# A change to a kernel

A Trainium2 kernel in raw Bass. Each change is traced through the code before it is run; then its result is given, and at the end why.

## The inputs

From the reference program:

~~~python
D_MODEL = 1024
BATCH = 1
SEQ = 2048
DEPTH = 1
POOL_WIDTH = 256
POOL_GROUPS = 4
POOL_WINDOWS = (2, 4, 8, 16)
POOL_GROUP_DIM = POOL_WIDTH // POOL_GROUPS
HGRN_HEADS = 4
HGRN_DK = 64
HGRN_DV = 64
HGRN_WIDTH = HGRN_HEADS * HGRN_DV
HGRN_CHUNK = 64
MIN_F = 1e-20
CONV_WIDTH = 256
CONV_K = 3
DIFF_HEADS = 4
DIFF_DH = 64
DIFF_WIDTH = DIFF_HEADS * 2 * DIFF_DH
Q_BLOCK = 128
N_BRANCH = 4
EPS = 1e-6
NEG = -1e30
IN_SPLITS = (
    POOL_WIDTH, POOL_WIDTH,
    HGRN_HEADS * HGRN_DK, HGRN_HEADS * HGRN_DK, HGRN_WIDTH, HGRN_WIDTH,
    CONV_WIDTH, CONV_WIDTH, CONV_WIDTH, CONV_WIDTH,
    DIFF_WIDTH, DIFF_WIDTH, DIFF_WIDTH, DIFF_WIDTH,
    N_BRANCH * D_MODEL,
)
D_IN = sum(IN_SPLITS)
IN_OFFSETS = tuple(int(v) for v in np.cumsum(IN_SPLITS)[:-1])
kernel_name = "hybrid_pool_hgrn2_conv_diffattn_block"
_drawn_inputs = setup_inputs
def setup_inputs(seed: int = 0) -> dict:
    key = jax.random.key(seed)
    ks = jax.random.split(key, 20)
    def nrm(k, shape, s):
        return jax.random.normal(k, shape, jnp.float32) * s
    D = D_MODEL
    return {
        "x": nrm(ks[0], (BATCH, SEQ, D), 1.0),
        "c": nrm(ks[1], (BATCH, D), 1.0),
        "w_ada": nrm(ks[2], (DEPTH, D, 3 * D), 0.5 * D ** -0.5),
        "b_ada": nrm(ks[3], (DEPTH, 3 * D), 0.02),
        "g_pre": 1.0 + nrm(ks[4], (DEPTH, D), 0.1),
        "g_post": 1.0 + nrm(ks[5], (DEPTH, D), 0.1),
        "w_in": nrm(ks[6], (DEPTH, D, D_IN), D ** -0.5),
        "pool_w": nrm(ks[7], (DEPTH, POOL_GROUPS, POOL_GROUP_DIM, POOL_GROUP_DIM), POOL_GROUP_DIM ** -0.5),
        "pool_scale": 1.0 + nrm(ks[8], (DEPTH, POOL_WIDTH), 0.1),
        "hgrn_lb": nrm(ks[9], (DEPTH, HGRN_HEADS * HGRN_DK), 1.0),
        "hgrn_norm": 1.0 + nrm(ks[10], (DEPTH, HGRN_DV), 0.1),
        "conv_w": nrm(ks[11], (DEPTH, CONV_K, CONV_WIDTH), CONV_K ** -0.5),
        "diff_lam": nrm(ks[12], (DEPTH, 4, DIFF_DH), 0.1),
        "diff_norm": 1.0 + nrm(ks[13], (DEPTH, 2 * DIFF_DH), 0.1),
        "w_merge_pool": nrm(ks[14], (DEPTH, POOL_WIDTH, D), POOL_WIDTH ** -0.5),
        "w_merge_hgrn": nrm(ks[15], (DEPTH, HGRN_WIDTH, D), HGRN_WIDTH ** -0.5),
        "w_merge_conv": nrm(ks[16], (DEPTH, CONV_WIDTH, D), CONV_WIDTH ** -0.5),
        "w_merge_diff": nrm(ks[17], (DEPTH, DIFF_WIDTH, D), DIFF_WIDTH ** -0.5),
        "w_out": nrm(ks[18], (DEPTH, D, D), D ** -0.5),
    }
def setup_inputs(seed=0):
    import zlib
    import numpy as np
    out = dict(_drawn_inputs(seed))
    spreads = {}
    factors = {'pool_scale': 4.326, 'hgrn_norm': 3.684, 'diff_lam': 8.0, 'diff_norm': 4.211}
    for name, (base, spread) in spreads.items():
        noise = np.random.default_rng([zlib.crc32(name.encode()), seed]).standard_normal(out[name].shape)
        drawn = base * np.exp(spread * noise) if base else spread * noise
        out[name] = __import__('jax').numpy.asarray(drawn.astype(out[name].dtype))
    for name, factor in factors.items():
        out[name] = (out[name] * factor).astype(out[name].dtype)
    return out
~~~

## The kernel

This version passes the check below. Parts that the changes do not touch are left out, as marked.

~~~python
import numpy as np
import concourse.bass as bass
from concourse import mybir
from contextlib import ExitStack
F32 = mybir.dt.float32
F32R = mybir.dt.float32r
U8 = mybir.dt.uint8
ACT = mybir.ActivationFunctionType
ALU = mybir.AluOpType
AX = mybir.AxisListType
P = 128
D = 1024
T = 2048
KD = D // P
KH = KD // 2
TG = 512
# ... lines 17 to 19 left out
MIX_TILES = 36
GATE_TILES = D_IN // P - MIX_TILES
LOCAL_TILES = 20
# ... lines 23 to 33 left out
HALVES = 2
TH = T // HALVES
PAIR_COLS = (24, 20, 28, 30, 32, 34, 26, 22) + (4, 6, 8, 0, 2, 10, 12, 14, 16, 18) + tuple(range(36, 68, 2))
NU = len(PAIR_COLS)
UNITS = HALVES * NU
PER = 7
PRODUCTS = PER * UNITS
REMADE = range(2, 6)
# ... lines 42 to 56 stand in the diff
def column(u):
    return PAIR_COLS[u % NU]
def made(n):
    return n < KEPT or n // PER - NU in REMADE
def stored(n):
    return n < KEPT and n // PER not in REMADE
# ... lines 63 to 67 left out
    return sum(stored(m) or not made(m) for m in range(n % RING, n, RING))
def kind(u):
    col = column(u)
    if col >= MIX_TILES or col < LOCAL_TILES:
        return "plain"
    return {20: "q", 24: "k", 28: "v", 32: "gate"}[col - col % 4]
def where(u, b):
    return column(u) + b // 2, TH * (u // NU) + TG * (b in (1, 2))
class Counts:
    def __init__(self):
        self.o_free, self.hb_free, self.index = {}, {}, {}
        self.low_index, self.turn_index = {}, {}
        o, hb, last = [0] * 4, [0] * 2, [None] * 4
# ... lines 81 to 87 stand in the diff
                    self.index[u, b] = p
                    self.hb_free[p] = hb[p % 2], low
                if what in ("plain", "gate", "k", "q"):
                    o[b] += 16
                    last[b] = ("stored", o[b])
# ... lines 93 to 110 left out
def trunk(nc, x, c, w_ada, b_ada, g_pre, g_post, w_in, consts, diff_lam, diff_norm, hgrn_lb, hgrn_norm, conv_w, pool_w, pool_scale,
          hT, wS, post_d, qB, kT, vT, gS, pT, gT, yT, w_merge, wmP):
    with ExitStack() as ctx:
        def sem(name):
            return ctx.enter_context(nc.semaphore(name))
        def tensors(stack, tag):
            return lambda name, shape, dt=F32: stack.enter_context(nc.sbuf_tensor(tag + name, shape, dt))
# ... lines 118 to 128 stand in the diff
        w_both = [sb(f"w_both{j}", [P, 2, KH, P], F32R) for j in range(RING)]
        w_hi, w_lo = [b[:, 0, :, :] for b in w_both], [b[:, 1, :, :] for b in w_both]
# ... lines 131 to 133 left out
        S = sb("S", [P, 2, P])
# ... lines 135 to 143 left out
        gb = [ctx.enter_context(nc.psum_tensor(f"gb{j}", [P, TG], F32)) for j in range(2)]
        with ExitStack() as first:
            sb, ps = tensors(first, "A_"), banks(first, "A_")
            x_all = sb("x_all", [P, 8, D])
            ada_acc = sb("ada_acc", [P, 2 * D])
            h11, h21 = sb("h11", [P, KH, TG]), sb("h21", [P, KH, TG])
            square = sb("square", [P, D])
            col_rows = sb("col_rows", [4 * KD, P])
            c_sig, c_act = sb("c_sig", [P, KD]), sb("c_act", [P, KD])
            g_col, b_col = sb("g_col", [P, KD]), sb("b_col", [P, 2 * KD])
            mod, sc1, gs = sb("mod", [P, 2 * KD]), sb("sc1", [P, KD]), sb("gs", [P, KD])
# ... lines 155 to 158 left out
            all_ones, ones = sb("all_ones", [P, P]), sb("ones", [P, 1])
            tp = [ps(f"tp{j}", [P, TG]) for j in range(5)]
            vb = ps("vb", [P, KH, P])
            tp.append(vb[:, :, :].rearrange("p k t -> p (k t)"))
            turned_cols = gb[1][:, COLS:COLS + 4 * KD]
# ... lines 164 to 171 stand in the diff
            sb, ps = tensors(second, "C_"), banks(second, "C_")
            PROBS = 6
            prob = [sb(f"prob{j}", [P, 2, TG]) for j in range(PROBS)]
            at = [sb(f"at{j}", [P, 4, P]) for j in range(2)]
            ks = sb("ks", [P, 2, T], F32R)
            v_tok = sb("v_tok", [P, NT, P])
            QT = 3
# ... lines 179 to 194 left out
        with ExitStack() as third:
# ... lines 196 to 206 left out
            X, QX = sb("X", [P, 2, NL, P]), sb("QX", [P, 2, NL, P])
# ... lines 208 to 226 left out
        s_made, whi, wlo = sem("s_made"), sem("w_hi_ready"), sem("w_lo_ready")
        w_kept = [sem(f"w_kept{j}") for j in range(RING)]
        product_done, copied, summed = sem("product_done"), sem("copied"), sem("summed")
        o_stored, hb_stored = [sem(f"o_stored{b}") for b in range(4)], [sem(f"hb_stored{j}") for j in range(2)]
        out_hi, out_lo, turned_v, copied_v = sem("out_hi"), sem("out_lo"), sem("turned_v"), sem("copied_v")
        h_hi_ready, h_lo_ready = sem("h_hi_ready"), sem("h_lo_ready")
        stage_loaded = [sem(f"stage_loaded{j}") for j in range(STAGES)]
        dchain, achain, pchain = sem("dchain"), sem("achain"), sem("pchain")
# ... lines 235 to 261 left out
        ada_in, ada_used, mod_summed = [sem_a(f"ada_in{j}") for j in range(KD)], sem_a("ada_used"), sem_a("mod_summed")
        mod_ready = sem_a("mod_ready")
        x_in = [sem_a(f"x_in{t}") for t in range(8)]
        squared, rooted, inverted, xn_ready = (sem_a(n) for n in ("squared", "rooted", "inverted", "xn_ready"))
        turned, h_by_v, h_by_a = sem_a("turned"), sem_a("h_by_vector"), sem_a("h_by_scalar")
        t1_made, t2_made, t3_made, t4_made = (sem_a(n) for n in ("t1_made", "t2_made", "t3_made", "t4_made"))
        h11_stored, h21_stored, h_stored = sem_a("h11_stored"), sem_a("h21_stored"), sem_a("h_stored")
# ... lines 269 to 271 left out
        def evicted(half, q):
# ... lines 273 to 286 stand in the diff
            return h_lo_ready, hi_count(half, j, kk)
# ... lines 288 to 290 left out
        ada_v = w_ada.rearrange("a (k p) n -> p (a k) n", p=P)
# ... lines 292 to 305 left out
        for half, (at0, span) in enumerate(ATTENTION):
# ... lines 307 to 312 left out
        def piece(half, s, lag=0):
# ... lines 314 to 342 left out
        def _(sp):
# ... lines 344 to 349 left out
            def load_w2(u):
                v = in_order(u)
                if v >= 2:
                    sp.wait_ge(wlo, PER * (v - 1))
                sp.dma_start(w2[v % 2][:, :, :], w_v[:, KH:KD, column(u) * P:(column(u) + 2) * P]).then_inc(w2_loaded[v % 2], 16)
            def output_made(u, b):
# ... lines 356 to 362 stand in the diff
                to = pT[col, :, t:t + TG] if col < LOCAL_TILES else gT[(col - MIX_TILES) % KD, t // TG, :, (col - MIX_TILES) // KD, :]
                sp.dma_start(to, o[b][:, :]).then_inc(o_stored[b], 16)
            def store_split(u, b):
                col, t = where(u, b)
                x = COUNTS.index[u, b] % 2
# ... lines 368 to 373 left out
                else:
                    to = qB[col - 20, t // P:t // P + 4].rearrange("b l m d t -> l (m d) b t")
# ... lines 376 to 389 left out
            def unit_of(half, col):
                return half * NU + PAIR_COLS.index(col - col % 2)
            def load_x(half, t):
# ... lines 393 to 399 stand in the diff
                else:
                    sp.wait_ge(mod_summed, 2)
                sp.dma_start(row_in, ada_v[:, k, 2 * D:3 * D]).then_inc(row_loaded, 16)
            def split_done(half, j, kk):
                sp.wait_ge(h_hi_ready, hi_count(half, j, kk))
                sp.wait_ge(*lo_count(half, j, kk))
# ... lines 406 to 538 left out
            sp.dma_start(col_rows[KD:3 * KD, :], b_ada[:, 0:2 * D].rearrange("a (k p) -> (a k) p", p=P)).then_inc(first_in, 16)
            sp.dma_start(col_rows[3 * KD:4 * KD, :], g_pre.rearrange("a (k p) -> (a k) p", p=P)).then_inc(first_in, 16)
# ... lines 541 to 559 stand in the diff
                         diff_lam.rearrange("a l d -> a (l d)").to_broadcast([P, 4 * DH])).then_inc(consts_in, 16)
# ... lines 561 to 567 left out
            sp.dma_start(pool_sc[:, :], pool_scale.rearrange("a (n p) -> p (a n)", p=P), allow_slow_non_contiguous=True).then_inc(consts_in, 16)
# ... lines 569 to 575 stand in the diff
                u, j = divmod(n, PER)
                if stored(n + LEAD - 1):
                    store_weights(n + LEAD - 1)
                if j == 1 and made(PER * (u + 1)):
# ... lines 580 to 589 stand in the diff
                        split_done(0, jj, 1)
                if PREP <= n < PREP + 8:
                    load_x(1, n - PREP)
                for kk in range(2):
                    if n == PREP + 14 + kk:
                        sp.wait_ge(*evicted(1, 2 * kk + 1))
# ... lines 596 to 672 left out
            sp.sem_clear(packed)
# ... lines 674 to 685 stand in the diff
        def _(pool):
            tt = nc.gpsimd.tensor_tensor
            chain = [0]
            def link(ins):
                chain[0] += 1
                ins.then_inc(pchain, 1)
# ... lines 692 to 698 stand in the diff
                pool.wait_ge(s_made, 4 * u + 1)
                tt(w1[:, :, P:2 * P], w1[:, :, P:2 * P], w2[u % 2][:, :, P:2 * P], ALU.add).then_inc(s_made, 1)
            def sum_s2(u):
                pool.wait_ge(s_made, 4 * u + 2)
# ... lines 703 to 710 stand in the diff
                    pool.wait_ge(cf_ready, i + 1)
# ... lines 712 to 792 left out
        def _(act):
            a = nc.scalar.activation
            chain = [0]
            def link(ins):
                chain[0] += 1
# ... lines 798 to 804 stand in the diff
                    if ring_uses(n):
                        act.wait_ge(w_kept[n % RING], 16 * ring_uses(n))
# ... lines 807 to 813 left out
            def load_weights(n):
                act.wait_ge(product_done, n - RING + 1)
                if stored(n - RING):
                    act.wait_ge(w_kept[n % RING], 16 * ring_uses(n))
                act.dma_start(w_both[n % RING][:, :, :, :].bitcast(F32).rearrange("p l k c -> p (l k c)"), wS[n - KEPT]).then_inc(w_kept[n % RING], 16)
            def output_free(u, b):
                if COUNTS.o_free[u, b] is not None:
# ... lines 821 to 839 stand in the diff
                    act.wait_ge(hb_stored[COUNTS.index[u, b] % 2], stored)
                if low:
                    act.wait_ge(out_lo, low)
            def out_high(u, b):
                x = COUNTS.index[u, b] % 2
# ... lines 845 to 851 left out
            def copy_v(u, b):
# ... lines 853 to 855 left out
                a(hb[x][:, :], vb[:, :, :].rearrange("p b e -> p (b e)"), ACT.Copy).then_inc(copied_v, 1)
            def root_x(half, t):
# ... lines 858 to 860 left out
                act.wait_ge(squared, y + 1)
# ... lines 862 to 875 stand in the diff
            def high_change(j, kk):
                if kk == 0:
                    act.wait_ge(product_done, PER * (NU - 1) + j + 1)
                act.wait_ge(stage_loaded[(2 * j + kk) % STAGES], 16 * ((2 * j + kk) // STAGES + 1))
                a(parts(h_hi[j], kk), stage[(2 * j + kk) % STAGES], ACT.Copy).then_inc(h_hi_ready, 1)
# ... lines 881 to 968 left out
            def tokens(i):
# ... lines 970 to 972 left out
                a(tok[:, :, :], b6[:, :, :], ACT.Copy).then_inc(tok_ready, 1)
            act.wait_ge(cols_turned, 1)
            a(c_sig[:, :], turned_cols[:, 0:KD], ACT.Sigmoid).then_inc(c_ready, 1)
# ... lines 976 to 1018 stand in the diff
                                copy_v(v, b)
# ... lines 1020 to 1088 left out
        def _(dve):
            tt, ts, stt = nc.vector.tensor_tensor, nc.vector.tensor_scalar, nc.vector.scalar_tensor_tensor
# ... lines 1091 to 1095 left out
            def low(n):
# ... lines 1097 to 1109 stand in the diff
                    dve.wait_ge(o_stored[b] if what == "stored" else turned_v, value)
            def out_low(u, b):
                x = COUNTS.index[u, b] % 2
                dve.wait_ge(out_hi, COUNTS.low_index[u, b] + 1)
                if kind(u) == "gate":
# ... lines 1115 to 1120 left out
            def norm_x(half, t):
                y = 8 * half + t
                dve.wait_ge(rooted, y + 1)
                nc.vector.reciprocal(rstd_x[:, y:y + 1], rt[:, y:y + 1]).then_inc(inverted, 1)
                dve.wait_ge(inverted, y + 1)
# ... lines 1126 to 1152 stand in the diff
                else:
                    dve.wait_ge(*lo_count(0, 1, 1))
                tt(parts(h21, kk), parts(h21, kk), parts(t2, kk), ALU.subtract).then_inc(t4_made, 1)
            def low_h(j, kk, half, src):
                dve.wait_ge(h_hi_ready, hi_count(half, j, kk))
                tt(parts(h_lo[j], kk), src, parts(h_hi[j], kk).bitcast(F32), ALU.subtract).then_inc(h_lo_ready, 1)
# ... lines 1159 to 1313 left out
            def finish(i):
# ... lines 1315 to 1320 left out
                stt(yh[:, :, :], rs[:, :, :], norm_h[:, :], sgate[i % 2][:, :, :], ALU.mult, ALU.mult).then_inc(fin_done, 1)
# ... lines 1322 to 1324 left out
            link(tt(c_act[:, :], turned_cols[:, 0:KD], c_sig[:, :], ALU.mult))
# ... lines 1326 to 1343 stand in the diff
                dve.wait_ge(mod_summed, m + 1)
# ... lines 1345 to 1396 stand in the diff
                    lv = lam_in[:, :, :].rearrange("p (a b) d -> p a b d", b=2)
                    link(tt(lam_p[:, :, :], lv[:, :, 0, :], lv[:, :, 1, :], ALU.mult))
                    nc.vector.tensor_reduce(lam_s[:, :], lam_p[:, :, :], AX.X, ALU.add).then_inc(lam_summed, 1)
                    tt(lb_x[:, :], lb_x[:, :], lb_x[:, :], ALU.subtract).then_inc(lb_sub, 1)
                    link(ts(norm_d[:, :], norm_d[:, :], 1.0 - LAM_INIT, None, ALU.mult))
# ... lines 1402 to 1496 left out
        def _(pe):
# ... lines 1498 to 1513 stand in the diff
                    else:
                        pe.wait_ge(w_kept[n % RING], 16 * (ring_uses(n) + 1))
# ... lines 1516 to 1522 stand in the diff
                    mm(to, hi[:, k, :], h_lo[j][:, k, :], start=False, stop=False, skip_group_check=True)
                    last = mm(to, lo[:, k, :], h_hi[j][:, k, :], start=False, stop=(k == KH - 1), skip_group_check=True)
                if part:
                    last.then_inc(product_done, 1)
            def turn_x(half, q):
                g, k = divmod(q, 8)
                pe.wait_ge(xn_ready, 8 * half + 4 * g + 4)
                if last_in_bank(half, q):
                    pe.wait_ge(*evicted(*last_in_bank(half, q)))
# ... lines 1532 to 1544 stand in the diff
                pe.wait_ge(row_used, KD)
                pe.wait_ge(*evicted(1, 15))
                pe.wait_ge(*evicted(1, 11))
                for half in range(2):
                    last = mm(tp[half][:, :], all_ones[:, :], row[:, half * TG:(half + 1) * TG], start=True, stop=True)
                last.then_inc(row_summed, 1)
            def output_made(u, b):
# ... lines 1552 to 1558 stand in the diff
                    pe.wait_ge(copied_v, v_turns[0])
# ... lines 1560 to 1563 left out
                for y in range(4):
                    last = nc.tensor.transpose(vb[:, y, :], o[b][:, y * P:(y + 1) * P], ident[:, :])
                last.then_inc(turned_v, 1)
                v_turns[0] += 1
            def scores(z):
# ... lines 1569 to 1576 left out
                for m in range(2):
# ... lines 1578 to 1580 left out
                    bank = sc[q % 3]
                    mm(bank[:, 0:w], qt[i % QT][:, 0, m, :], ks[:, m, p * TG:p * TG + w], start=True, stop=False)
                    last = mm(bank[:, 0:w], qt[i % QT][:, 1, m, :], ks[:, m, p * TG:p * TG + w], start=False, stop=True)
                    if z == begin[i]:
                        last = mm(bank[:, w - P:w], ident_r[:, :], causal_r[:, :], start=False, stop=True,
                                  skip_group_check=True)
# ... lines 1587 to 1628 left out
            def rounds(i, r):
# ... lines 1630 to 1639 left out
                for y in range(4):
                    level = 4 * (r % 2) + y
                    for h in range(2):
# ... lines 1643 to 1646 left out
                        else:
                            last = mm(score[r % 2][:, h, y, :], k_s[i % 2][rows_h, t, :], q_s[i % 2][rows_h, t, :], start=True, stop=True)
                last.then_inc(r_done, 1)
            def outputs(i):
# ... lines 1651 to 1659 left out
                for t in range(2):
                    mm(b6[:, t, :], S[:, t, :], qe[:, t, :], start=True, stop=False, skip_group_check=True)
                    for h in range(2):
                        mm(b6[64 * h:64 * h + 64, t, :], tok[:, t, 64 * h:64 * h + 64], AT[:, t, h, :], start=False, stop=True,
                           skip_group_check=True)
                for t in range(2):
                    mm(b6[:, 2 + t, :], pool_bd[:, t, :], win[:, t, :], start=True, stop=True, skip_group_check=True)
                for t in range(2):
                    last = mm(b7[:, t, :], tok[:, 2 + t, :], tok[:, t, :], start=True, stop=True)
# ... lines 1669 to 1673 left out
            def transposes(i):
# ... lines 1675 to 1678 left out
                for t in range(2):
                    nc.tensor.transpose(b6[:, t, :], in3[i % 2][:, 4 + t, :], ident[:, :])
                    last = nc.tensor.transpose(b6[:, 2 + t, :], kt[:, t, :], ident[:, :])
# ... lines 1682 to 1693 stand in the diff
                        product(n, part)
                    if (n, part) in att_at:
# ... lines 1696 to 1707 stand in the diff
                if n == PREP + 28:
# ... lines 1709 to 1722 left out
def merge_and_output(nc, x, wmP, w_out, gT, yT, post_d, out):
    with ExitStack() as ctx:
        def sb(name, shape, dt=F32):
            return ctx.enter_context(nc.sbuf_tensor("D_" + name, shape, dt))
        def sem(name):
            return ctx.enter_context(nc.semaphore("D_" + name))
        GB = 4
# ... lines 1730 to 1740 left out
        gate = [sb(f"gate{j}", [P, 4, TG]) for j in range(GB)]
# ... lines 1742 to 1870 left out
            def low(n, d):
                dve.wait_ge(m_hi_ready, n + 1)
                tt(m_lo[:, d, :], gate[d % GB][:, 0, :], m_hi[:, d, :].bitcast(F32), ALU.subtract).then_inc(m_lo_ready, 1)
# ... lines 1874 to 2048 left out
def hybrid_trunk(nc, A, consts, out):
    pT = nc.dram_tensor("pT_scratch", [LOCAL_TILES, P, T], F32).ap()
    gT = nc.dram_tensor("gT_scratch", [KD, NG, P, GATE_TILES // KD, TG], F32).ap()
    yT = nc.dram_tensor("yT_scratch", [NG, P, YC, TG], F32).ap()
    qB = nc.dram_tensor("qB_scratch", [HEADS, NT, 2, 2, DH, P], F32).ap()
# ... lines 2054 to 2056 left out
    wS = nc.dram_tensor("wS_scratch", [KEPT, P, 2 * KH * P], F32).ap()
# ... lines 2058 to 2081 left out
~~~

## The check

Each version is built for the chip and then run in the instruction-level simulator with its race detector on. The run must end, and the outputs must be finite and agree with the reference within bounds. A version can fail by a data race, a semaphore race, a deadlock, NaN or inf, wrong values, a read of memory that it has not written, or a refusal by the build. The simulator fills memory that was never written with NaN and refuses most reads of bytes that still belong to an earlier tile. The race detector takes semaphore waits and drains, with what follows from them, as order. Queue order serves between TensorE's matmuls and transposes, except in the row-tile case below; on another engine it does not order a compute instruction's write after an earlier compute instruction's read, whatever the distance. It also counts as data races, when nothing orders them, two engines on one PSUM bank and 32-partition quadrant, reads included; two matmuls from different row tiles of one tiling mode into one bank and quadrant; and two Pool instructions in which different Q7 cores both read or both write the same 16 partitions, the cores being counted from each operand's start partition. A wait on an engine's compute instruction covers its earlier compute instructions. Most reads of SBUF or PSUM bytes last written under another tensor's name are refused, padding included.

## Change 1, to the kernel above

~~~diff
--- before.py
+++ after.py
@@ -42,15 +42,39 @@
 KEPT = PER * NU
 SLOTS = PRODUCTS + 10
 LEAD, RING = 3, 4
-FIRST_ORDER = (0, 1, 2, 3, 5, 4, 6)
-TURN_BANK = ((0, 1, 2, 3, 4, 5, 0, 1, 2, 3, 2, 3, 4, 0, 1, 2), tuple(q % 5 for q in range(16)))
-WHOLE = 4
+FIRST_ORDER = (0, 3, 2, 5, 1, 4, 6)
+TURN_ORDER = ((0, 1, 2, 3, 8, 9, 10, 11, 4, 5, 6, 7, 12, 13, 14, 15), tuple(range(16)))
+TURN_BANK = ((0, 1, 2, 3, 2, 3, 4, 5, 4, 5, 0, 1, 0, 1, 0, 1), tuple(q % 5 for q in range(16)))
 COLS = 64
-ADA_GROUPS = (((4, 5), (6, 7)), ((4, 5, 6), (7,)))
-EVICT_V = ((4, 5), (0, 1, 2, 3, 8, 9, 10, 11))
-EVICT_A = ((0, 1, 2, 3, 8, 9, 10, 11, 6, 7, 12, 13, 14, 15), (4, 5, 6, 7, 12, 13, 14, 15))
+ADA_GROUPS = ((0, 1), (2, 3), (4, 5, 6), (7,))
+EVICT_V = ((1, 3, 9, 11, 13, 15), (0, 1, 2, 3, 8, 9, 10, 11))
+EVICT_A = ((0, 2, 8, 10, 12, 14, 4, 5, 6, 7), (4, 5, 6, 7, 12, 13, 14, 15))
 OUT_SLOT = {0: 3, 2: 6, 1: 7, 3: 8}
+FIRST_OUT = {0: 5, 1: 6, 2: 7, 3: 8}
 COPIED, SUMMED = (0, 2, 3, 6), (1, 4, 5)
+SUM_OF = {0: 1, 2: 4, 1: 5}
+def job(n):
+    u, j = divmod(n, PER)
+    return (u, FIRST_ORDER[j]) if u == 0 else (u, j)
+def place(u, j):
+    return FIRST_ORDER.index(j) if u == 0 else j
+def bank(n):
+    u, j = job(n)
+    return j % 2 if u == 0 else n % 2
+def bank_before(n):
+    same = [m for m in range(max(0, n - PER), n) if bank(m) == bank(n)]
+    return same[-1] if same else None
+def copied_at(u, j):
+    return 4 * u + 1 + sum(place(u, i) < place(u, j) for i in COPIED)
+def summed_at(u, j):
+    return 3 * u + 1 + sum(place(u, i) < place(u, j) for i in SUMMED)
+def out_slots(u):
+    return FIRST_OUT if u == 0 else OUT_SLOT
+def out_unit(n, b):
+    for u in (0, (n - OUT_SLOT[b]) // PER):
+        if 0 <= u < UNITS and PER * u + out_slots(u)[b] == n:
+            return u
+    return None
 ATTENTION = ((50, 60), (284, 71))
 BEGIN = (40, 270)
 MIX_BASE = [130 + 12 * i for i in range(8)] + [372 + 25 * i // 2 for i in range(8)]
@@ -81,7 +105,7 @@
         self.o_total, self.hb_total, self.low_total = {}, {}, {}
         p = low = turned = 0
         for u in range(UNITS):
-            for b in OUT_SLOT:
+            for b in out_slots(u):
                 self.o_free[u, b] = last[b]
                 what = kind(u)
                 if what != "plain":
@@ -118,11 +142,11 @@
         def banks(stack, tag):
             return lambda name, shape: stack.enter_context(nc.psum_tensor(tag + name, shape, F32))
         sb = tensors(ctx, "")
-        h_hi, h_lo = [sb("h_hi0", [P, KH, TG], F32R)], [sb("h_lo0", [P, KH, TG], F32R)]
+        h_hi, h_lo = ({j: sb(f"{name}{j}", [P, KH, TG], F32R) for j in FIRST_ORDER[0:2]} for name in ("h_hi", "h_lo"))
         with ExitStack() as zero:
             ada = [zero.enter_context(nc.sbuf_tensor(f"A_ada{k}", [P, 2 * D], F32)) for k in range(KD)]
-        h_hi += [sb(f"h_hi{j}", [P, KH, TG], F32R) for j in range(1, PER)]
-        h_lo += [sb(f"h_lo{j}", [P, KH, TG], F32R) for j in range(1, PER)]
+        for j in FIRST_ORDER[2:]:
+            h_hi[j], h_lo[j] = sb(f"h_hi{j}", [P, KH, TG], F32R), sb(f"h_lo{j}", [P, KH, TG], F32R)
         w1 = sb("w1", [P, KH, 2 * P])
         w2 = [sb(f"w2_{j}", [P, KH, 2 * P]) for j in range(2)]
         s2, s3 = sb("s2", [P, KH, P]), sb("s3", [P, KH, P])
@@ -164,8 +188,9 @@
             xt = [x_all[:, t, :] for t in range(8)]
             quarter = lambda ap: ap.rearrange("p (k t) -> p k t", t=TG)
             two = lambda a: quarter(x_all[:, a:a + 2, :].rearrange("p a n -> p (a n)"))
-            h12, h22, t2 = two(0), two(2), two(4)
-            operand = (h11, h21, t2, h11, h12, h22, h21)
+            h22, t2 = two(2), two(4)
+            quarters = ((h11, two(0), h21, h22), (h11, h21, two(0), h22))
+            operand = [(a, b, t2, a, c, d, b) for a, b, c, d in quarters]
             row_in, row = ada_acc[:, 0:D], ada_acc[:, D:2 * D]
             rows = [x_all[:, 6 + t, :] for t in range(2)]
         with ExitStack() as second:
@@ -273,14 +298,19 @@
             if q in EVICT_V[half]:
                 return h_by_v, half * len(EVICT_V[0]) + EVICT_V[half].index(q) + 1
             return h_by_a, half * len(EVICT_A[0]) + EVICT_A[half].index(q) + 1
-        def rows_of_h(q):
-            return (h11, h21, h12, h22)[q // 4][:, q % 4, :]
+        def rows_of_h(half, q):
+            return quarters[half][q // 4][:, q % 4, :]
+        def turned_at(half, q):
+            return 16 * half + TURN_ORDER[half].index(q) + 1
         def last_in_bank(half, q):
-            turns = [(m, r) for m in range(half + 1) for r in range(q if m == half else 16)]
+            turns = [(m, r) for m in range(half + 1) for r in TURN_ORDER[m]]
+            turns = turns[:turns.index((half, q))]
             same = [(m, r) for m, r in turns if TURN_BANK[m][r] == TURN_BANK[half][q]]
             return same[-1] if same else None
         def ada_half(ap, m):
             return ap.rearrange("p (s c) -> p s c", s=2)[:, :, m * TG:(m + 1) * TG]
+        def ada_group(k):
+            return [k in ks for ks in ADA_GROUPS].index(True)
         def hi_count(half, j, kk):
             return 2 * (PER * half + (j if half else FIRST_ORDER.index(j))) + kk + 1
         def lo_count(half, j, kk):
@@ -356,7 +386,7 @@
                 if b == 3:
                     sp.wait_ge(copied, 4 * u + 4)
                 else:
-                    sp.wait_ge(summed, 3 * u + {0: 1, 2: 2, 1: 3}[b])
+                    sp.wait_ge(summed, summed_at(u, SUM_OF[b]))
             def store_plain(u, b):
                 col, t = where(u, b)
                 output_made(u, b)
@@ -393,7 +423,7 @@
                 sp.dma_start(xt[t], x[0, half * TH + t * P:half * TH + (t + 1) * P, :]).then_inc(x_in[t], 16)
             def store_operand(j, kk):
                 sp.dma_start(hT[j, :, kk * 2 * TG:(kk + 1) * 2 * TG],
-                             operand[j][:, 2 * kk:2 * kk + 2, :].rearrange("p k t -> p (k t)")).then_inc({0: h11_stored, 1: h21_stored}.get(j, h_stored), 16)
+                             operand[1][j][:, 2 * kk:2 * kk + 2, :].rearrange("p k t -> p (k t)")).then_inc({0: h11_stored, 1: h21_stored}.get(j, h_stored), 16)
             def load_row(k):
                 if k:
                     sp.wait_ge(row_used, k)
@@ -541,19 +571,17 @@
             sp.dma_start(ident[:, :], consts["ident"]).then_inc(first_in, 16)
             for t in range(4):
                 load_x(0, t)
-            def load_ada(k):
-                sp.dma_start(ada[k][:, :], ada_v[:, k, 0:2 * D]).then_inc(ada_in[k], 16)
             def load_ada_half(m, k):
-                group = [k in ks for ks in ADA_GROUPS[m]].index(True)
-                sp.dma_start(ada_half(ada[k], m), ada_half(ada_v[:, k, 0:2 * D], m)).then_inc(ada_in[WHOLE + 2 * m + group], 16)
-            for k in range(WHOLE):
-                load_ada(k)
-                load_x(0, 4 + k)
-            for k in range(WHOLE, KD):
+                sp.dma_start(ada_half(ada[k], m), ada_half(ada_v[:, k, 0:2 * D], m)).then_inc(ada_in[4 * m + ada_group(k)], 16)
+            for k in range(KD):
                 load_ada_half(0, k)
+                if k in (1, 3, 4, 5):
+                    load_x(0, 4 + (1, 3, 4, 5).index(k))
             load_w1(0)
+            for k in range(2):
+                load_ada_half(1, k)
             load_w2(0)
-            for k in range(WHOLE, KD):
+            for k in range(2, KD):
                 load_ada_half(1, k)
             load_w2(1)
             sp.dma_start(lam_in[:, :, :].rearrange("p a d -> p (a d)"),
@@ -569,7 +597,7 @@
             sp.dma_start(inv_count[:, :], consts["inv_count"]).then_inc(consts_in, 16)
             def store_weights(n):
                 sp.wait_ge(wlo, made_before(n) + 1)
-                sp.dma_start(wS[n], w_both[n % RING][:, :, :, :].bitcast(F32).rearrange("p l k c -> p (l k c)")).then_inc(w_kept[n % RING], 16)
+                sp.dma_start(wS[PER * job(n)[0] + job(n)[1]], w_both[n % RING][:, :, :, :].bitcast(F32).rearrange("p l k c -> p (l k c)")).then_inc(w_kept[n % RING], 16)
             for n in range(LEAD - 1):
                 store_weights(n)
             for n in range(SLOTS):
@@ -580,10 +608,10 @@
                     load_w1(u + 1)
                 if j == 4 and made(PER * (u + 2)):
                     load_w2(u + 2)
-                for b, off in OUT_SLOT.items():
+                for b in OUT_SLOT:
                     for late in range(3):
-                        v, r = divmod(n - off - late, PER)
-                        if r == 0 and 0 <= v < UNITS and {"plain": 0, "v": 2}.get(kind(v), 1) == late:
+                        v = out_unit(n - late, b)
+                        if v is not None and {"plain": 0, "v": 2}.get(kind(v), 1) == late:
                             (store_plain if late == 0 else store_split if late == 1 else store_v)(v, b)
                 if n == PREP:
                     for jj in range(PER):
@@ -674,12 +702,12 @@
             for b in range(4):
                 sp.wait_ge(o_stored[b], COUNTS.o_total[UNITS - 1][b])
         def source(n):
-            u, j = divmod(n, PER)
+            u, j = job(n)
             u = in_order(u)
             return (w1[:, :, 0:P], w2[u % 2][:, :, 0:P], s2[:, :, :], w1[:, :, P:2 * P], s3[:, :, :],
-                    w2[u % 2][:, :, 0:P], w2[u % 2][:, :, P:2 * P])[j]
+                    w2[u % 2][:, :, 0:P] if u else s2[:, :, :], w2[u % 2][:, :, P:2 * P])[j]
         def operand_part(j, kk):
-            return operand[j][:, 2 * kk:2 * kk + 2, :]
+            return operand[0][j][:, 2 * kk:2 * kk + 2, :]
         def parts(to, kk):
             return to[:, 2 * kk:2 * kk + 2, :]
         @block.gpsimd
@@ -692,7 +720,7 @@
                 pool.wait_ge(pchain, chain[0])
             def sum_s3_s1(u):
                 if u:
-                    pool.wait_ge(wlo, PER * (u - 1) + 5)
+                    pool.wait_ge(wlo, PER * (u - 1) + 1 + place(u - 1, 4))
                 pool.wait_ge(w1_loaded, 16 * (u + 1))
                 tt(s3[:, :, :], w1[:, :, 0:P], w1[:, :, P:2 * P], ALU.subtract).then_inc(s_made, 1)
                 pool.wait_ge(w2_loaded[u % 2], 16 * (u // 2 + 1))
@@ -703,8 +731,9 @@
                 tt(s2[:, :, :], w1[:, :, P:2 * P], w1[:, :, 0:P], ALU.subtract).then_inc(s_made, 1)
             def sum_s4(u):
                 pool.wait_ge(s_made, 4 * u + 3)
-                pool.wait_ge(wlo, PER * u + 2)
-                tt(w2[u % 2][:, :, 0:P], w2[u % 2][:, :, 0:P], s2[:, :, :], ALU.subtract).then_inc(s_made, 1)
+                pool.wait_ge(wlo, PER * u + (2 if u else 1 + place(0, 2)))
+                to = w2[u % 2][:, :, 0:P] if u else s2[:, :, :]
+                tt(to, w2[u % 2][:, :, 0:P], s2[:, :, :], ALU.subtract).then_inc(s_made, 1)
             def scale_second(z):
                 i, p = pieces[z]
                 if z == begin[i]:
@@ -798,7 +827,7 @@
                 ins.then_inc(achain, 1)
                 act.wait_ge(achain, chain[0])
             def high(n):
-                u, j = divmod(n, PER)
+                u, j = job(n)
                 u = in_order(u)
                 if n >= RING:
                     act.wait_ge(product_done, n - RING + 1)
@@ -821,19 +850,19 @@
                     what, value = COUNTS.o_free[u, b]
                     act.wait_ge(o_stored[b] if what == "stored" else turned_v, value)
             def copy_out(n):
-                u, j = divmod(n, PER)
+                u, j = job(n)
                 act.wait_ge(product_done, n + 1)
                 b = {0: 0, 2: 1, 3: 3, 6: 3}[j]
                 if j == 6:
-                    act.wait_ge(summed, 3 * u + 2)
+                    act.wait_ge(summed, summed_at(u, 4))
                 else:
                     output_free(u, b)
-                a(o[b][:, :], gb[n % 2][:, :], ACT.Copy).then_inc(copied, 1)
+                a(o[b][:, :], gb[bank(n)][:, :], ACT.Copy).then_inc(copied, 1)
             def output_made(u, b):
                 if b == 3:
                     act.wait_ge(copied, 4 * u + 4)
                 else:
-                    act.wait_ge(summed, 3 * u + {0: 1, 2: 2, 1: 3}[b])
+                    act.wait_ge(summed, summed_at(u, SUM_OF[b]))
             def out_free(u, b):
                 stored, low = COUNTS.hb_free[COUNTS.index[u, b]]
                 if stored:
@@ -862,14 +891,15 @@
                 a(rt[:, y:y + 1], ss[:, y:y + 1], ACT.Sqrt, bias=epsb[:, :], scale=1.0 / D).then_inc(rooted, 1)
             def evict(half, q):
                 k = q % 8
-                act.wait_ge(turned, 16 * half + q + 1)
+                act.wait_ge(turned, turned_at(half, q))
                 if half and q < 8:
                     act.wait_ge(*lo_count(0, PER - 1, 1))
-                a(rows_of_h(q), tp[TURN_BANK[half][q]][:, :], ACT.Identity, scale=gs[:, k:k + 1],
+                a(rows_of_h(half, q), tp[TURN_BANK[half][q]][:, :], ACT.Identity, scale=gs[:, k:k + 1],
                   bias=mod[:, k:k + 1]).then_inc(h_by_a, 1)
             def high_h(j, kk):
                 if j in (0, 1, 5):
-                    act.wait_ge(*evicted(0, {0: (1, 3), 1: (5, 7), 5: (13, 15)}[j][kk]))
+                    for q in range(2):
+                        act.wait_ge(*evicted(0, {0: 0, 1: 4, 5: 12}[j] + 2 * kk + q))
                 else:
                     act.wait_ge({2: t2_made, 3: t1_made, 4: t3_made, 6: t4_made}[j], kk + 1)
                 a(parts(h_hi[j], kk), operand_part(j, kk), ACT.Copy).then_inc(h_hi_ready, 1)
@@ -976,43 +1006,39 @@
             act.wait_ge(ones_set, 3)
             for t in range(8):
                 root_x(0, t)
+            act.wait_ge(mod_ready, 1)
+            for q in (0, 2):
+                evict(0, q)
+            for kk in range(2):
+                high_h(0, kk)
+            for q in (8, 10):
+                evict(0, q)
             high(0)
-            act.wait_ge(mod_ready, 1)
             for kk in range(2):
-                for q in (2 * kk, 2 * kk + 1):
-                    evict(0, q)
-                high_h(0, kk)
-            for q in (8, 9):
-                evict(0, q)
+                high_h(3, kk)
             for n in range(1, LEAD):
                 high(n)
-            for q in (10, 11):
+            act.wait_ge(mod_ready, 2)
+            for q in (12, 14, 4, 5):
                 evict(0, q)
-            act.wait_ge(mod_ready, 2)
-            for q in (6, 7):
-                evict(0, q)
-            for kk in range(2):
-                high_h(1, kk)
-            for q in range(12, 16):
-                evict(0, q)
-            for kk in range(2):
-                high_h(2, kk)
             for n in range(SLOTS):
-                u, j = divmod(n, PER)
-                if n and n - 1 < PRODUCTS and (n - 1) % PER in COPIED:
+                if n and n - 1 < PRODUCTS and job(n - 1)[1] in COPIED:
                     copy_out(n - 1)
                 if n + LEAD < PRODUCTS:
                     if made(n + LEAD):
                         high(n + LEAD)
                     else:
                         load_weights(n + LEAD)
-                if n < 4:
+                if n == 2:
+                    for q in (6, 7):
+                        evict(0, q)
+                if n < PER - 2:
                     for kk in range(2):
-                        high_h(FIRST_ORDER[3 + n], kk)
-                for b, off in OUT_SLOT.items():
+                        high_h(FIRST_ORDER[2 + n], kk)
+                for b in OUT_SLOT:
                     for late in range(2):
-                        v, r = divmod(n - off - late, PER)
-                        if r == 0 and 0 <= v < UNITS:
+                        v = out_unit(n - late, b)
+                        if v is not None:
                             if late == 0 and kind(v) in ("q", "k", "gate"):
                                 out_high(v, b)
                             if late == 1 and kind(v) == "v":
@@ -1097,13 +1123,13 @@
                 dve.wait_ge(whi, made_before(n) + 1)
                 tt(w_lo[n % RING][:, :, :], source(n), w_hi[n % RING][:, :, :].bitcast(F32), ALU.subtract).then_inc(wlo, 1)
             def add_out(n):
-                u, j = divmod(n, PER)
+                u, j = job(n)
                 b, c = {1: (0, 0), 4: (2, 3), 5: (1, 1)}[j]
                 dve.wait_ge(product_done, n + 1)
-                dve.wait_ge(copied, 4 * u + {1: 1, 4: 3, 5: 2}[j])
+                dve.wait_ge(copied, copied_at(u, {1: 0, 4: 3, 5: 2}[j]))
                 if j == 4:
                     output_free(u, b)
-                tt(o[b][:, :], gb[n % 2][:, :], o[c][:, :], ALU.add).then_inc(summed, 1)
+                tt(o[b][:, :], gb[bank(n)][:, :], o[c][:, :], ALU.add).then_inc(summed, 1)
             def output_free(u, b):
                 if COUNTS.o_free[u, b] is not None:
                     what, value = COUNTS.o_free[u, b]
@@ -1126,27 +1152,35 @@
                 ts(xt[t], xt[t], rstd_x[:, y:y + 1], None, ALU.mult).then_inc(xn_ready, 1)
             def evict(half, q):
                 k = q % 8
-                dve.wait_ge(turned, 16 * half + q + 1)
+                dve.wait_ge(turned, turned_at(half, q))
                 if half and q < 8:
                     dve.wait_ge(h_hi_ready, 2 * PER)
-                ts(rows_of_h(q), tp[TURN_BANK[half][q]][:, :], gs[:, k:k + 1], mod[:, k:k + 1], ALU.mult, ALU.add).then_inc(h_by_v, 1)
+                ts(rows_of_h(half, q), tp[TURN_BANK[half][q]][:, :], gs[:, k:k + 1], mod[:, k:k + 1], ALU.mult, ALU.add).then_inc(h_by_v, 1)
+            def pair_evicted(half, q):
+                for r in (q, q + 1):
+                    dve.wait_ge(*evicted(half, r))
             def t1(half, kk):
-                dve.wait_ge(*evicted(half, 11))
+                h11, h21, h12, h22 = quarters[half]
+                pair_evicted(half, 8 + 2 * kk)
                 if half:
                     dve.wait_ge(h11_stored, 16 * 2)
                 else:
-                    dve.wait_ge(h_lo_ready, 2)
+                    dve.wait_ge(*lo_count(0, 0, 1))
                 tt(parts(h11, kk), parts(h12, kk), parts(h11, kk), ALU.subtract).then_inc(t1_made, 1)
             def t2_(half, kk):
-                dve.wait_ge(*evicted(half, 15))
+                h11, h21, h12, h22 = quarters[half]
+                pair_evicted(half, 12 + 2 * kk)
+                dve.wait_ge(turned, 16 * half + 16)
                 dve.wait_ge(t1_made, 2 * half + kk + 1)
                 tt(parts(t2, kk), parts(h22, kk), parts(h11, kk), ALU.subtract).then_inc(t2_made, 1)
             def t3(half, kk):
+                h11, h21, h12, h22 = quarters[half]
                 if half:
                     dve.wait_ge(*evicted(1, 15))
                 dve.wait_ge(t1_made, 2 * half + 2)
                 tt(parts(h12, kk), parts(h22, kk), parts(h12, kk), ALU.subtract).then_inc(t3_made, 1)
             def t4(half, kk):
+                h11, h21, h12, h22 = quarters[half]
                 dve.wait_ge(t2_made, 2 * half + kk + 1)
                 if half:
                     dve.wait_ge(h21_stored, 16 * 2)
@@ -1326,18 +1360,13 @@
             for t in range(4):
                 norm_x(0, t)
             def add_ada(k):
-                dve.wait_ge(ada_in[k], 16)
+                dve.wait_ge(ada_in[ada_group(k)], 16 * len(ADA_GROUPS[ada_group(k)]))
+                to, part = ada_half(ada_acc, 0), ada_half(ada[k], 0)
                 if k == 0:
-                    ts(ada_acc[:, :], ada[0][:, :], c_act[:, 0:1], None, ALU.mult).then_inc(ada_used, 1)
+                    ts(to, part, c_act[:, 0:1], None, ALU.mult).then_inc(ada_used, 1)
                 else:
                     dve.wait_ge(ada_used, k)
-                    stt(ada_acc[:, :], ada[k][:, :], c_act[:, k:k + 1], ada_acc[:, :], ALU.mult, ALU.add).then_inc(ada_used, 1)
-            def add_ada_half(m, k):
-                group = [k in ks for ks in ADA_GROUPS[m]].index(True)
-                if k == ADA_GROUPS[m][group][0]:
-                    dve.wait_ge(ada_in[WHOLE + 2 * m + group], 16 * len(ADA_GROUPS[m][group]))
-                dve.wait_ge(ada_used, k + m * (KD - WHOLE))
-                stt(ada_half(ada_acc, m), ada_half(ada[k], m), c_act[:, k:k + 1], ada_half(ada_acc, m), ALU.mult, ALU.add).then_inc(ada_used, 1)
+                    stt(to, part, c_act[:, k:k + 1], to, ALU.mult, ALU.add).then_inc(ada_used, 1)
             def finish_mod(m):
                 pair = lambda ap: ap.rearrange("p (s k) -> p s k", s=2)[:, :, KH * m:KH * m + KH]
                 rows_m = slice(KH * m, KH * m + KH)
@@ -1345,52 +1374,50 @@
                 link(tt(pair(mod[:, :]), pair(gb[m][:, 0:2 * KD]), pair(b_col[:, :]), ALU.add))
                 link(ts(sc1[:, rows_m], mod[:, KD + KH * m:KD + KH * m + KH], 1.0, None, ALU.add))
                 tt(gs[:, rows_m], sc1[:, rows_m], g_col[:, rows_m], ALU.mult).then_inc(mod_ready, 1)
-            for k in range(WHOLE):
+            for k in range(KD):
                 add_ada(k)
-                norm_x(0, 4 + k)
-            for k in range(WHOLE, KD):
-                add_ada_half(0, k)
+                if k in (1, 3, 5, 6):
+                    norm_x(0, 4 + (1, 3, 5, 6).index(k))
+            finish_mod(0)
+            dve.wait_ge(mod_ready, 1)
+            for q in (1, 3, 9, 11):
+                evict(0, q)
             low(0)
-            finish_mod(0)
-            for k in range(WHOLE, KD):
-                add_ada_half(1, k)
             for kk in range(2):
                 low_h(0, kk, 0, operand_part(0, kk))
-            low(1)
+            for kk in range(2):
+                t1(0, kk)
+            for kk in range(2):
+                low_h(3, kk, 0, operand_part(3, kk))
+            for n in range(1, LEAD):
+                low(n)
             finish_mod(1)
             dve.wait_ge(mod_ready, 2)
-            for q in (4, 5):
+            for q in (13, 15):
                 evict(0, q)
-            low(2)
-            t1(0, 0)
-            for kk in range(2):
-                low_h(1, kk, 0, operand_part(1, kk))
-            t1(0, 1)
             for kk in range(2):
                 t2_(0, kk)
-            for kk in range(2):
-                low_h(2, kk, 0, operand_part(2, kk))
             for n in range(SLOTS):
-                if n and n - 1 < PRODUCTS and (n - 1) % PER in SUMMED:
+                if n and n - 1 < PRODUCTS and job(n - 1)[1] in SUMMED:
                     add_out(n - 1)
                 taken = [hs for hs in att_slot(n)[:1] if hs[0] == 0]
                 for half, s in taken:
                     end_units(half, s)
                 if n + LEAD < PRODUCTS and made(n + LEAD):
                     low(n + LEAD)
-                if n == 0:
+                if n == 2:
                     for kk in range(2):
                         t3(0, kk)
-                if n == 2:
+                if n in (0, 1, 2, 4, 5):
+                    j = FIRST_ORDER[2 + (0, 1, 2, 4, 5).index(n)]
+                    for kk in range(2):
+                        low_h(j, kk, 0, operand_part(j, kk))
+                if n == 4:
                     for kk in range(2):
                         t4(0, kk)
-                if n < 4:
-                    j = FIRST_ORDER[3 + n]
-                    for kk in range(2):
-                        low_h(j, kk, 0, operand_part(j, kk))
-                for b, off in OUT_SLOT.items():
-                    v, r = divmod(n - off, PER)
-                    if r == 0 and 0 <= v < UNITS and kind(v) in ("q", "k", "gate"):
+                for b in OUT_SLOT:
+                    v = out_unit(n, b)
+                    if v is not None and kind(v) in ("q", "k", "gate"):
                         out_low(v, b)
                 if n == 4:
                     dve.wait_ge(consts_in, 16 * 10)
@@ -1498,16 +1525,16 @@
             mm = nc.tensor.matmul
             v_turns, turns = [0], [0]
             def bank_free(n):
-                if n >= 2:
-                    u, j = divmod(n - 2, PER)
+                if bank_before(n) is not None:
+                    u, j = job(bank_before(n))
                     if j in SUMMED:
-                        pe.wait_ge(summed, 3 * u + SUMMED.index(j) + 1)
+                        pe.wait_ge(summed, summed_at(u, j))
                     else:
-                        pe.wait_ge(copied, 4 * u + COPIED.index(j) + 1)
+                        pe.wait_ge(copied, copied_at(u, j))
             def operand_ready(half, j):
                 pe.wait_ge(*lo_count(half, j, 1))
             def product(n, part):
-                u, j = divmod(n, PER)
+                u, j = job(n)
                 if part == 0:
                     if made(n):
                         pe.wait_ge(wlo, made_before(n) + 1)
@@ -1516,7 +1543,7 @@
                     if u % NU == 0:
                         operand_ready(u // NU, j)
                     bank_free(n)
-                to, fresh = gb[n % 2][:, :], j in (0, 1, 3)
+                to, fresh = gb[bank(n)][:, :], j in (0, 1, 3)
                 hi, lo = w_hi[n % RING], w_lo[n % RING]
                 for k in range(part * KH // 2, (part + 1) * KH // 2):
                     mm(to, hi[:, k, :], h_hi[j][:, k, :], start=(fresh and k == 0), stop=False, skip_group_check=True)
@@ -1532,13 +1559,21 @@
                 for y in range(4):
                     last = nc.tensor.transpose(tp[TURN_BANK[half][q]][:, y * P:(y + 1) * P], xt[4 * g + y][:, k * P:(k + 1) * P], ident[:, :])
                 last.then_inc(turned, 1)
-            def modulate(m):
-                pe.wait_ge(ada_used, KD + m * (KD - WHOLE))
+            def mod_columns(m):
+                return [KD * s + KH * m + y for s in range(2) for y in range(KH)]
+            def modulate_first():
+                pe.wait_ge(ada_used, KD)
                 pe.wait_ge(ones_set, 3)
-                for s in range(2):
-                    for y in range(KD * s + KH * m, KD * s + KH * m + KH):
-                        last = mm(gb[m][:, y:y + 1], ada_acc[:, y * P:(y + 1) * P], ones[:, :], start=True, stop=True)
+                for y in mod_columns(0):
+                    last = mm(gb[0][:, y:y + 1], ada_acc[:, y * P:(y + 1) * P], ones[:, :], start=True, stop=True)
                 last.then_inc(mod_summed, 1)
+            def modulate_second(k):
+                pe.wait_ge(ada_in[4 + ada_group(k)], 16 * len(ADA_GROUPS[ada_group(k)]))
+                for y in mod_columns(1):
+                    last = mm(gb[1][:, y:y + 1], ada[k][:, y * P:(y + 1) * P], c_act[:, k:k + 1],
+                              start=(k == 0 and y == KH), stop=(k == KD - 1), skip_group_check=True)
+                if k == KD - 1:
+                    last.then_inc(mod_summed, 1)
             def turn_columns():
                 nc.tensor.transpose(turned_cols, col_rows[:, :], ident[0:4 * KD, 0:4 * KD]).then_inc(cols_turned, 1)
             def sum_row():
@@ -1552,7 +1587,7 @@
                 if b == 3:
                     pe.wait_ge(copied, 4 * u + 4)
                 else:
-                    pe.wait_ge(summed, 3 * u + {0: 1, 2: 2, 1: 3}[b])
+                    pe.wait_ge(summed, summed_at(u, SUM_OF[b]))
             def turn_v(u, b):
                 output_made(u, b)
                 if v_turns[0]:
@@ -1682,12 +1717,16 @@
                 last.then_inc(t_done, 1)
             pe.wait_ge(first_in, 64)
             turn_columns()
-            for q in range(6):
+            for q in TURN_ORDER[0][0:6]:
                 turn_x(0, q)
-            modulate(0)
-            for q in range(6, 12):
+            modulate_first()
+            for k in range(KD):
+                modulate_second(k)
+                if k < 4:
+                    for q in TURN_ORDER[0][6 + 2 * k:8 + 2 * k]:
+                        turn_x(0, q)
+            for q in TURN_ORDER[0][14:16]:
                 turn_x(0, q)
-            modulate(1)
             for n in range(SLOTS):
                 for part in range(2):
                     if n < PRODUCTS:
@@ -1696,12 +1735,9 @@
                         attention_ahead(*att_at[n, part])
                     if (n, part) in att_behind:
                         attention_behind(*att_behind[n, part])
-                if n == 0:
-                    for q in range(12, 16):
-                        turn_x(0, q)
-                for b, off in OUT_SLOT.items():
-                    v, r = divmod(n - off, PER)
-                    if r == 0 and 0 <= v < UNITS and kind(v) == "v":
+                for b in OUT_SLOT:
+                    v = out_unit(n, b)
+                    if v is not None and kind(v) == "v":
                         turn_v(v, b)
                 if 0 <= n - PREP - 9 < 16:
                     turn_x(1, n - PREP - 9)
~~~

### Trace

1. Hunks in order.
- Constants: FIRST_ORDER (0,3,2,5,1,4,6), TURN_ORDER, TURN_BANK, ADA_GROUPS, EVICT_V/A, FIRST_OUT, and helpers job, place, bank, bank_before, copied_at, summed_at, out_unit.
- Counts: output order per unit.
- h_hi/h_lo become dicts; j=0 and 3 lie below the A_ada area, the rest above it.
- quarters: in half 0 the role h21 sits in two(0), the role h12 in buffer h21.
- rows_of_h, turned_at, last_in_bank, ada_group.
- SP: summed_at, operand[1], ada halves in 8 groups, wS index, store slots.
- source, s3/s4 sums: unit 0's S4 goes into s2.
- ACT: copy_out, evict, high_h, start order, loop.
- DVE: add_out, t1 to t4, add_ada, start order, loop.
- PE: bank_free, product, modulate_first/second, turn order.

2. Product order in unit 0. n=0..6 gives j=0,3,2,5,1,4,6 in banks 0,1,0,1,1,0,0. `fresh = j in (0, 1, 3)`. Does accumulation survive? Bank 0 sees 0 fresh, then 2, 4, 6 adding. Bank 1 sees 3 fresh, 5 adding, then 1 fresh. Before, bank 0 had 0,2,4,6 and bank 1 had 1,3,5. The partial sums are identical. The unit 1 parity is n%2: n=7 in bank 1, 9 in bank 1.

3. Release of banks. bank_before: n=2→0 (copied 1), 3→1 (copied 2), 4→3 (summed 1), 5→2 (copied 3), 6→5 (summed 3), 7→4 (summed 2), 8→6 (copied 4), 9→7. copied_at in unit 0: j0=1, j3=2, j2=3, j6=4; ACT copies after products 0,1,2,6, the same order. summed_at: j5=1, j1=2, j4=3; DVE adds after products 3,4,5. add_out j5 waits copied 3 (o[1] made), j1 copied 1, j4 copied 2; copy of j6 into o[3] waits summed 3, which is j4's read of o[3]. For u≥1 the formulas give 4u+1,2,3,4 and 3u+1,2,3 as before. Closed.

4. n=1 has no bank_before, yet gb[1] holds modulation columns and turned_cols. Can product 1 overwrite gb[1] before finish_mod(1) reads it? Its waits are wlo≥2 and lo_count(0,3,1), both raised by DVE before finish_mod(1), so these do not order it. But PE issues `for q in TURN_ORDER[0][14:16]` before the slots, and turn_x(0,14) uses bank 0, whose last user is q=12. It waits evicted(0,12), an ACT instruction after `act.wait_ge(mod_ready, 2)`. That follows the read of gb[1]. Closed by that chain.

5. modulate_second. Does it meet readers of turned_cols in gb[1]? modulate_first waited ada_used 8, DVE instructions after c_act; c_act itself follows the ACT sigmoid through c_ready, presumably in lines left out just above it, with the g_col and b_col reads. The printed order has nothing reading turned_cols after c_act. Flags: the first write, k=0 and y=4, starts and clears the bank's bits; y=5,6,7,12..15 find them clear and overwrite; k≥1 adds. This is the first idiom of the Trainium skill's page on PSUM: first_mm only on the first matmul, disjoint columns. turned_cols data at columns 64 on need not survive. Columns y=4..7 and 12..15 are ada columns 512..1023 and 1536..2047, exactly ada_half 1. ada_acc half 0 holds columns 0..511 and 1024..1535, what modulate_first reads. Operands are F32 in SBUF with output [128,1]; legal.

6. ada_in: groups 0..3 at half 0, 4..7 at half 1, 8 semaphores. Increments are 32,32,48,16 and each wait takes the whole group's total, so no partial completion passes.

7. Overlay on A_ada. The area is 8×8 KiB = 64 KiB. Above h_hi0, h_hi3, h_lo0, h_lo3 come ten 8 KiB tensors, 80 KiB, so w1 stays above. The first write there is high_h(2), ACT slot 0, after mod_ready 2, hence after mod_summed 2 (all PE reads) and the DVE reads. j=0 and 3, split earlier, lie outside. No growth: 14 h tensors as before.

8. Evictions onto x_all. Role h21 (q4..7) goes to two(0), tiles 0 and 1; turns q0..7 read those tiles. evict(5) writes tile 0 columns 512..1023 while q6 and q7 turns read 768..1023; its own wait is only turned 10. Is that a race? ACT issues `for q in (12, 14, 4, 5)`: evict 12 waits turned 13 and 14 waits 15, so all of q0..7 are turned. Closed by ACT's earlier waits. q12..15 into tiles 2,3: turned ≥13. t2 into tiles 4,5 waits turned 16, all of q8..15.

9. Turn banks: q10 after 0, 11 after 1, 4 after 2, 5 after 3, 6 after 8, 7 after 9, 12 after 10, 13 after 11, 14 after 12, 15 after 13. Evict counts: V order 1,3,9,11,13,15 and A order 0,2,8,10,12,14,4,5,6,7 match the code order. Does a cycle form? q4..13 need only evictions under mod_ready 1; mod_ready 2 needs modulate_second(7), before q14 in PE order. No cycle. Half 1 finds the last users q14, 15, 4, 5, 6.

10. Operand splits. high_h order 0,3, then slots 0..4: 2,5,1,4,6; low_h order 0,3, then slots 0,1,2,4,5: the same. hi_count uses FIRST_ORDER.index. t1 waits lo_count(0,0,1) before overwriting h11; t3 waits t1_made 2; t4 waits lo_count(0,1,1), from low_h(1) at slot 2. high_h(4) at ACT slot 3 needs t3 at DVE slot 2; high_h(6) at ACT slot 4 needs t4 at DVE slot 4. DVE slot 4 begins with add_out(3), needing product 3 (operand j5, split in slot 1). Product 5 needs low_h(4), slot 4; product 6 needs low_h(6), slot 5. It advances.

11. S4 in s2 for unit 0. `pool.wait_ge(wlo, PER * u + (2 if u else 1 + place(0, 2)))` is wlo 3, low(2), the last reader of S2; low(2) itself waited whi. w2a remains intact for j1 at n=4. sum_s2(1) overwrites s2: it follows sum_s3_s1(1), which waits wlo 6, past low(3). load_w2(2) waits wlo 7. The waits in high (left out) by j, and load_w1's, are not visible; high is the one place where j3 before j2 depends on an unseen line.

12. Outputs. Unit 0 is kind k. out slots 5,6,7,8 for b=0,1,2,3; results exist at slots 5,4,6,7. ACT, DVE and SP all use out_unit, and Counts iterates out_slots, so hb indices agree. Unit 1's first output is slot 10. For later units n=PER·u+OUT_SLOT[b] as before. wS index PER*0+j makes the half-1 loads find natural order.

13. Half 1 uses quarters[1], the old buffers; operand[1] feeds hT. `evict` waits on splits 14 of half 0 before reusing h11 and h21; h21's half-0 readers (j4) are in that count. load_x(1,·) waits all split_done before refilling two(0). Closed.

14. `bank` also names a local in scores, which is local to that function only and does not hide bank(n) in product.

15. Nothing printed breaks. The riskiest new access is product 1's start in gb[1], with no bank wait; it is closed by turn_x(0,14) waiting on evicted(0,12) behind mod_ready 2. Remaining doubt is high's left-out waits. A pass is forecast.

Verdict before the run: it passes the check (chance of passing: 82 in 100).

### Result

The version passed the check. It also gave the right result on a Trainium2 chip.

## Why change 1 passed

A near version failed with a data race:

~~~text
RaceCondition: Single-core race (core 0)
READ(A_gs) without proper synchronization with prior op WRITE(A_gs) which is DVE instruction #30, but this READ is only synchronized with DVE instructions through #29.
Prior Instruction I-10146 : DVE TensorTensor wait:S[dchain]>=4 out=[dt.float32@A_gs_set:[[8, 128], [1, 4]]] in=[dt.float32@A_sc1_set:[[8, 128], [1, 4]], dt.float32@A_g_col_set:[[8, 128], [1, 4]]] op=AluOpType.mult  update:S[A_mod_ready]++1
[cut]
~~~

From that version to this one:

~~~diff
--- before.py
+++ after.py
@@ -1380,4 +1380,5 @@
                     norm_x(0, 4 + (1, 3, 5, 6).index(k))
             finish_mod(0)
+            dve.wait_ge(mod_ready, 1)
             for q in (1, 3, 9, 11):
                 evict(0, q)
~~~

The place that the near version breaks is the new set of DVE evictions straight after `finish_mod(0)`. Its last instruction writes `gs[:, rows_m]`, columns 0 to 3, and increments `mod_ready`. The next compute instructions, `evict(0, q)` for q = 1, 3, 9, 11, read `gs[:, k:k + 1]` with k = q % 8, so columns 1 and 3, as a per-partition scalar. The line `dve.wait_ge(mod_ready, 1)` orders that read.

The near version differs by this line alone. Its message names the pair's first half: DVE instruction #30, I-10146, the multiply into `A_gs_set` with `S[A_mod_ready]++1`. The read of `A_gs` is synchronized only through #29. The reader is not named; likely it is `evict(0, 1)`.

The deciding rule comes from the message and from the Trainium skill's Vector engine page: same-engine order does not make a read after a write safe, and a `[P,1]` operand read straight after its write was measured stale on trn2. The near version was not run on a chip in what is printed.

In the kernel before the change the DVE evicted only 4 and 5 in the first half, behind `dve.wait_ge(mod_ready, 2)`. ACT has its own `act.wait_ge(mod_ready, 1)`. The second DVE group, 13 and 15, reads columns 5 and 7 behind `mod_ready` 2.

The trace in hindsight. The forecast was right. One phrase of step 1 is wrong: the other h tensors do not all lie above the A_ada area; they are allocated after `zero` closes, and so all but the two of j = 6 lie over it, as step 7's sizes show. The trace never tested the DVE read of `gs` after `finish_mod(0)`, which the near version's race is about; step 9 names evictions "under mod_ready 1" but only for a cycle. Its own riskiest place, product 1 in gb[1], recounts: `turn_x(0, 14)` waits for q = 12 in bank 0, which ACT evicts after `mod_ready` 2. Steps 4 and 15 thus close a real risk, but not this one.

Step 5 rested on left-out lines for the `c_ready` wait and the column reads ("presumably"), step 11 on `in_order` and on the waits in `high`. The pass settles these for the simulator's check; the chip's right result is a separate finding.

To carry over. When a change moves consumers on the same Vector queue directly behind the instruction that writes their per-partition scalar, check for a wait on that writer's own increment between them, even when another engine already waits on it.
